# A change to a kernel

A Trainium2 kernel in Tile for eight cores. Each change is traced through the code before it is run; then its result is given, and at the end why.

## The inputs

From the reference program:

~~~python
D_MODEL = 1024
BATCH = 1
SEQ = 1024
DEPTH = 1
HEAD_DIM = 64
H_GROUP = D_MODEL // 128
W_GROUP = H_GROUP * HEAD_DIM
N_GROUPS = 3
D_MIX = N_GROUPS * W_GROUP
D_IN = N_GROUPS * 4 * W_GROUP + H_GROUP
CHUNK = 64
N_LEFT_CHUNKS = 8
BAND = (N_LEFT_CHUNKS + 1) * CHUNK
REL_CLIP = 128
Q_BLOCK = 128
EPS = 1e-6
kernel_name = "hymba_style_sb_chunk_fox_hybrid"
_drawn_inputs = setup_float32
def setup_float32(seed: int = 0) -> dict:
    key = jax.random.key(0)
    ks = jax.random.split(key, 10)
    f32 = jnp.float32
    x = jax.random.normal(ks[0], (BATCH, SEQ, D_MODEL), f32)
    norm_g = 1.0 + 0.02 * jax.random.normal(ks[1], (DEPTH, D_MODEL), f32)
    w_in = jax.random.normal(ks[2], (DEPTH, D_MODEL, D_IN), f32) * D_MODEL ** -0.5
    b_forget = 3.0 + 0.5 * jax.random.normal(ks[3], (DEPTH, H_GROUP), f32)
    q_norm_ch = 1.0 + 0.02 * jax.random.normal(ks[4], (DEPTH, HEAD_DIM), f32)
    k_norm_ch = 1.0 + 0.02 * jax.random.normal(ks[5], (DEPTH, HEAD_DIM), f32)
    q_norm_fox = 1.0 + 0.02 * jax.random.normal(ks[6], (DEPTH, HEAD_DIM), f32)
    k_norm_fox = 1.0 + 0.02 * jax.random.normal(ks[7], (DEPTH, HEAD_DIM), f32)
    rel_bias = 0.5 * jax.random.normal(ks[8], (DEPTH, H_GROUP, 2 * REL_CLIP + 1), f32)
    w_out = jax.random.normal(ks[9], (DEPTH, D_MIX, D_MODEL), f32) * D_MIX ** -0.5
    return {"x": x, "norm_g": norm_g, "w_in": w_in, "b_forget": b_forget,
            "q_norm_ch": q_norm_ch, "k_norm_ch": k_norm_ch,
            "q_norm_fox": q_norm_fox, "k_norm_fox": k_norm_fox,
            "rel_bias": rel_bias, "w_out": w_out}
def setup_float32(seed=0):
    import zlib
    import numpy as np
    out = dict(_drawn_inputs(seed))
    spreads = {}
    factors = {'norm_g': 6.671,
     'q_norm_ch': 8.0,
     'k_norm_ch': 8.0,
     'q_norm_fox': 8.0,
     'k_norm_fox': 8.0,
     'rel_bias': 3.834}
    for name, (base, spread) in spreads.items():
        noise = np.random.default_rng([zlib.crc32(name.encode()), seed]).standard_normal(out[name].shape)
        drawn = base * np.exp(spread * noise) if base else spread * noise
        out[name] = __import__('jax').numpy.asarray(drawn.astype(out[name].dtype))
    for name, factor in factors.items():
        out[name] = (out[name] * factor).astype(out[name].dtype)
    return out
def setup_inputs():
    return {k: jnp.asarray(v).astype(jnp.bfloat16) for k, v in setup_float32(0).items()}
~~~

## The kernel

This version passes the check below.

~~~python
import concourse.bass as bass
import concourse.tile as tile
from concourse import mybir
from concourse import replica_groups as rgs
BF = mybir.dt.bfloat16
FH = mybir.dt.float16
F32 = mybir.dt.float32
ALU = mybir.AluOpType
ACT = mybir.ActivationFunctionType
AX = mybir.AxisListType
NEG = -1.0e30
def input_shard_spec():
    return {}
def kernel(tc, ins, outs):
    nc = tc.nc
    x, w_in, w_out = ins["x"], ins["w_in"], ins["w_out"]
    out = outs[0]
    pid = nc.partition_id()
    S, D, NB = 1024, 1024, 8
    import contextlib
    with contextlib.ExitStack() as ctx:
        ctx.enter_context(nc.allow_non_contiguous_dma(reason="small strided parameter loads"))
        const = ctx.enter_context(tc.tile_pool(name="const", bufs=1))
        work = ctx.enter_context(tc.tile_pool(name="work", bufs=2))
        ps = ctx.enter_context(tc.tile_pool(name="ps", bufs=6, space=bass.MemoryType.PSUM))
        dram = ctx.enter_context(tc.tile_pool(name="dram", bufs=1, space=bass.MemoryType.DRAM))
        ET = mybir.EngineType
        MAN = {ET.Activation, ET.DVE, ET.PE, ET.Pool}
        ctx.enter_context(tc.manual_schedule(engines=MAN))
        def pst():
            return ps.tile([128, 512], F32, name="ps")
        def ptt(dt):
            return ps.tile([128, 1024], dt, name="pt", tag="pt", bufs=2)
        xall = const.tile([128, NB, D], BF, name="xall")
        xn = [xall[:, b, :] for b in range(NB)]
        wq = const.tile([128, 8, 129], BF, name="wq")
        wn = const.tile([128, 8, 256], BF, name="wn")
        wv = const.tile([128, 8, 384], BF, name="wv")
        def load_x(b, eng):
            eng.dma_start(out=xn[b], in_=x[0, b * 128:(b + 1) * 128, :])
        def load_w(dst, sec, n):
            col = pid * n + sec * 512
            nc.sync.dma_start(out=dst, in_=w_in[0, :, bass.ds(col, n)].rearrange("(k p) c -> p k c", p=128))
        gcol_b = const.tile([128, 8], BF, name="gcol_b")
        rb = const.tile([1, 257], BF, name="rb")
        load_x(0, nc.scalar)
        nc.scalar.dma_start(out=gcol_b[:], in_=ins["norm_g"][0, :].rearrange("(k p) -> p k", p=128))
        load_x(1, nc.scalar)
        load_x(2, nc.scalar)
        load_w(wq[:, :, 0:64], 0, 64)
        load_w(wq[:, :, 64:128], 1, 64)
        load_w(wq[:, :, 128:129], 12, 1)
        bfg_b = const.tile([128, 1], BF, name="bfg_b")
        nc.sync.dma_start(out=bfg_b[:], in_=ins["b_forget"][0:1, bass.ds(pid, 1)].to_broadcast([128, 1]))
        for b in range(3, 8):
            load_x(b, nc.sync)
        nc.sync.dma_start(out=rb[:], in_=ins["rel_bias"][0, bass.ds(pid, 1), :])
        for j, sec in enumerate((4, 5, 8, 9)):
            load_w(wn[:, :, 64 * j:64 * j + 64], sec, 64)
        gn_b = const.tile([128, 3], BF, name="gn_b")
        colv = lambda a: ins[a][0, :].rearrange("(p o) -> p o", o=1)
        nc.sync.dma_start(out=gn_b[0:64, 0:1], in_=colv("q_norm_ch"))
        nc.sync.dma_start(out=gn_b[64:128, 0:1], in_=colv("k_norm_ch"))
        nc.sync.dma_start(out=gn_b[0:64, 1:2], in_=colv("q_norm_fox"))
        nc.sync.dma_start(out=gn_b[0:64, 2:3], in_=colv("k_norm_fox"))
        for g in range(3):
            load_w(wv[:, :, 64 * g:64 * g + 64], 4 * g + 2, 64)
        for g in range(3):
            load_w(wv[:, :, 192 + 64 * g:192 + 64 * g + 64], 4 * g + 3, 64)
        def tri(name, dt, val_on, val_off, op, base, cm, step):
            t = const.tile([128, 128], dt, name=name)
            nc.gpsimd.memset(t[:], val_on)
            nc.gpsimd.affine_select(out=t[:], in_=t[:], pattern=[[step, 128]], compare_op=op,
                                    fill=val_off, base=base, channel_multiplier=cm)
            return t
        idb = tri("idb", BF, 1.0, 0.0, ALU.is_equal, 0, 1, -1)
        mhalf = const.tile([128, 4], F32, name="mhalf")
        nc.gpsimd.memset(mhalf[:], -0.5)
        warm = const.tile([128, 512], BF, name="warm")
        nc.vector.memset(warm[:], 0.0)
        idh = const.tile([128, 128], FH, name="idh")
        nc.vector.tensor_copy(idh[:], idb[:])
        gcol = const.tile([128, 8], F32, name="gcol")
        for _ in range(7):
            p = pst()
            nc.tensor.matmul(p[:], warm[:, 0:128], warm[:], start=True, stop=True)
        hT = const.tile([128, 8, S], BF, name="hT")
        ss = const.tile([128, 8], F32, name="ss")
        rr = const.tile([128, 8], F32, name="rr")
        rh = const.tile([128, 8], F32, name="rh")
        e64 = const.tile([128, 8], F32, name="e64")
        ms = const.tile([128, 8], F32, name="ms")
        def stats(b):
            sq = work.tile([128, D], BF, name="sqx")
            c = slice(b, b + 1)
            nc.scalar.activation(sq[:], xn[b], ACT.Square, accum_out=ss[:, c])
        def stats1(b):
            c = slice(b, b + 1)
            nc.gpsimd.tensor_scalar(ms[:, c], ss[:, c], 1.0 / D, 1e-6, op0=ALU.mult, op1=ALU.add)
            nc.gpsimd.tensor_tensor(rr[:, c], ms[:, c], mhalf[:, 0:1], op=ALU.pow)
        def stats2():
            nc.gpsimd.tensor_scalar(e64[:], ms[:], 64e-6, None, op0=ALU.mult)
            nc.gpsimd.tensor_scalar(rh[:], rr[:], 0.5, None, op0=ALU.mult)
        def xT(b):
            p = ptt(BF)
            for k in range(8):
                nc.tensor.transpose(p[:, k * 128:(k + 1) * 128], xn[b][:, k * 128:(k + 1) * 128], idb[:])
            nc.vector.tensor_copy(hT[:, :, b * 128:(b + 1) * 128], p[:].rearrange("p (k t) -> p k t", k=8))
        wqs = const.tile([128, 8, 129], FH, name="wqs")
        wns = const.tile([128, 8, 256], FH, name="wns")
        wvs = const.tile([128, 8, 384], FH, name="wvs")
        def scale_w(dst, src, ks=range(8), eng=None):
            for k in ks:
                if eng is None:
                    nc.vector.tensor_scalar(dst[:, k, :], src[:, k, :], gcol[:, k:k + 1], None, op0=ALU.mult)
                else:
                    eng.activation(dst[:, k, :], src[:, k, :], ACT.Copy, scale=gcol[:, k:k + 1])
        qk = {n: const.tile([66, S], FH, name=n) for n in ("qS", "kS", "qC", "kC", "qF", "kF")}
        qS, kS, qC, kC, qF, kF = (qk[n] for n in ("qS", "kS", "qC", "kC", "qF", "kF"))
        nS = [const.tile([128, 128], FH, name=f"nS{b}") for b in range(2)]
        fb = const.tile([128, 8], F32, name="fb")
        fl = const.tile([128, 8], F32, name="fl")
        bfg = const.tile([128, 1], F32, name="bfg")
        vv = const.tile([128, 8, 3, 64], BF, name="vv")
        sg = const.tile([128, 8, 192], F32, name="sg")
        pS = {}
        def proj_sb(b):
            p = pst()
            for k in range(8):
                nc.tensor.matmul(p[:, 0:129], hT[:, k, b * 128:(b + 1) * 128], wqs[:, k, :],
                                 start=(k == 0), stop=(k == 7))
            n = work.tile([128, 128], FH, name="nS", bufs=4)
            nc.vector.tensor_scalar(n[:], p[:, 0:128], rr[:, b:b + 1], None, op0=ALU.mult)
            nc.scalar.activation(fb[:, b:b + 1], p[:, 128:129], ACT.Identity, scale=rr[:, b:b + 1], bias=bfg[:])
            pS[b] = n
        def sb_T(b):
            pt = pst()
            pv_ = pt[:].bitcast(FH) if hasattr(pt[:], "bitcast") else pt[:]
            for j in range(2):
                nc.tensor.transpose(pv_[:, j * 128:(j + 1) * 128], pS[b + j][:], idh[:])
            cs = slice(b * 128, (b + 2) * 128)
            nc.vector.tensor_scalar(qS[0:64, cs], pv_[0:64, 0:256], 0.125, None, op0=ALU.mult)
            nc.scalar.activation(kS[0:64, cs], pv_[64:128, 0:256], ACT.Copy)
        pre = const.tile([128, 8], F32, name="fpre")
        zero8 = const.tile([128, 8], F32, name="zero8")
        def fox_scan():
            nc.scalar.activation(fl[:], fb[:], ACT.Softplus, scale=-1.0)
            nc.vector.memset(pre[:, 0:1], 0.0)
            nc.vector.tensor_tensor_scan(pre[:, 1:8], fl[:, 0:7], zero8[:, 0:7], 0.0, op0=ALU.add, op1=ALU.add)
        def fox_cum():
            p = pst()
            nc.tensor.matmul(p[:, 0:8], ucum[:], fl[:], start=True, stop=False)
            nc.tensor.matmul(p[:, 0:8], onesf[:], pre[:], start=False, stop=True)
            nc.vector.tensor_copy(nn[:, :, 258], p[:, 0:8])
            nc.vector.tensor_tensor(nn[:, :, 259], p[:, 0:8], nn[:, :, 258], op=ALU.subtract)
        st = {}
        nn = const.tile([128, 8, 260], FH, name="nn")
        def proj_norm(b):
            p = pst()
            for k in range(8):
                nc.tensor.matmul(p[:, 0:256], hT[:, k, b * 128:(b + 1) * 128], wns[:, k, :],
                                 start=(k == 0), stop=(k == 7))
            sq = work.tile([128, 256], F32, name="sqh")
            nc.scalar.activation(sq[:], p[:, 0:256], ACT.Square)
            st["q", b] = (p, sq)
        def norm_red(b):
            p, sq = st["q", b]
            r = work.tile([128, 8], F32, name="rsh", bufs=4)
            nc.vector.tensor_reduce(r[:, 0:4], sq[:].rearrange("p (g c) -> p g c", g=4), axis=AX.X, op=ALU.add)
            nc.gpsimd.tensor_scalar(r[:, 4:8], r[:, 0:4], e64[:, b:b + 1], None, op0=ALU.add)
            nc.gpsimd.tensor_tensor(r[:, 4:8], r[:, 4:8], mhalf[:], op=ALU.pow)
            st["n", b] = (p, r)
        def norm_mul(b):
            p, r = st["n", b]
            n = nn[:, b, :]
            bc = lambda c: r[:, c:c + 2].unsqueeze(2).to_broadcast([128, 2, 64])
            nc.vector.tensor_tensor(n[:, 0:128].rearrange("p (g c) -> p g c", g=2),
                                    p[:, 0:128].rearrange("p (g c) -> p g c", g=2), bc(4), op=ALU.mult)
            nc.vector.tensor_tensor(n[:, 128:260].rearrange("p (g c) -> p g c", g=2)[:, :, 0:64],
                                    p[:, 128:256].rearrange("p (g c) -> p g c", g=2), bc(6), op=ALU.mult)
        pN = {}
        def norm_T(b):
            n = nn[:, b, :]
            j = b % 2
            if j == 0:
                pN[b // 2] = (ptt(FH), ptt(FH))
            pc, pf = pN[b // 2]
            nc.tensor.transpose(pc[:, j * 128:(j + 1) * 128], n[:, 0:128], idh[:])
            nc.tensor.transpose(pf[0:66, j * 128:(j + 1) * 128], n[:, 128:194], idh[:])
            nc.tensor.transpose(pf[0:66, 256 + j * 128:256 + (j + 1) * 128], n[:, 194:260], idh[:])
        def norm_ev(b):
            pc, pf = pN[b // 2]
            cs = slice((b - 1) * 128, (b + 1) * 128)
            nc.scalar.activation(qC[0:64, cs], pc[0:64, 0:256], ACT.Copy, scale=gn[0:64, 0:1])
            nc.scalar.activation(kC[0:64, cs], pc[64:128, 0:256], ACT.Copy, scale=gn[64:128, 0:1])
            nc.vector.tensor_scalar(qF[:, cs], pf[0:66, 0:256], gn[0:66, 1:2], None, op0=ALU.mult)
            nc.vector.tensor_scalar(kF[:, cs], pf[0:66, 256:512], gn[0:66, 2:3], None, op0=ALU.mult)
        def proj_v(b):
            p = pst()
            for k in range(8):
                nc.tensor.matmul(p[:, 0:384], hT[:, k, b * 128:(b + 1) * 128], wvs[:, k, :],
                                 start=(k == 0), stop=(k == 7))
            nc.vector.tensor_scalar(vv[:, b, :, :].rearrange("p g c -> p (g c)"), p[:, 0:192], rr[:, b:b + 1], None,
                                    op0=ALU.mult)
            gr = work.tile([128, 192], F32, name="gr", bufs=3)
            nc.scalar.activation(gr[:], p[:, 192:384], ACT.Copy, scale=rh[:, b:b + 1])
            st["g", b] = gr
        def gate(b):
            gr = st["g", b]
            th = work.tile([128, 192], F32, name="th")
            nc.scalar.activation(th[:], gr[:], ACT.Tanh)
            nc.vector.scalar_tensor_tensor(sg[:, b, :], th[:], 1.0, gr[:], op0=ALU.add, op1=ALU.mult)
        def c0_of(hf, kb):
            return max(0, kb * 128 - hf * 512)
        nkb = lambda hf: 4 * hf + 4
        lp, ap_ = {}, {}
        for hf in range(2):
            lp[hf] = const.tile([128, nkb(hf), 512], BF, name=f"lp{hf}")
            ap_[hf] = const.tile([128, nkb(hf), 512], BF, name=f"ap{hf}")
        wsb = ap_
        def sb_soft(hf, kb):
            c0 = c0_of(hf, kb)
            p = pst()
            q0 = hf * 512
            nc.tensor.matmul(p[:, c0:512], kS[:, kb * 128:(kb + 1) * 128], qS[:, q0 + c0:q0 + 512],
                             start=True, stop=True)
            nc.scalar.activation(lp[hf][:, kb, c0:512], p[:, c0:512], ACT.Softplus)
            nc.scalar.activation(ap_[hf][:, kb, c0:512], p[:, c0:512], ACT.Softplus, scale=-1.0)
            if kb >= 4 * hf:
                d = lp[hf][:, kb, c0:c0 + 128]
                nc.gpsimd.affine_select(out=d, in_=d, pattern=[[1, 128]], compare_op=ALU.is_gt,
                                        fill=0.0, base=0, channel_multiplier=-1)
        sufs = {hf: const.tile([128, nkb(hf), 512], BF, name=f"suf{hf}") for hf in range(2)}
        def sb_suf(hf, kb):
            if kb == 0:
                return
            ns = sufs[hf]
            c0 = c0_of(hf, kb)
            if kb == nkb(hf) - 1:
                nc.vector.tensor_copy(ns[:, kb, c0:512], lp[hf][:, kb, c0:512])
            else:
                cp = c0_of(hf, kb + 1)
                nc.vector.tensor_tensor(ns[:, kb, cp:512], ns[:, kb + 1, cp:512], lp[hf][:, kb, cp:512], op=ALU.add)
                if cp > c0:
                    nc.vector.tensor_copy(ns[:, kb, c0:cp], lp[hf][:, kb, c0:cp])
        def sb_w(hf, kb):
            last = kb == nkb(hf) - 1
            c0 = c0_of(hf, kb)
            p = pst()
            nc.tensor.matmul(p[:, c0:512], idb[:], ap_[hf][:, kb, c0:512], start=True, stop=False)
            nc.tensor.matmul(p[:, c0:512], ustr[:], lp[hf][:, kb, c0:512], start=False, stop=last)
            if not last:
                cp = c0_of(hf, kb + 1)
                nc.tensor.matmul(p[:, cp:512], onesb[:], sufs[hf][:, kb + 1, cp:512], start=False, stop=True)
            nc.scalar.activation(wsb[hf][:, kb, c0:512], p[:, c0:512], ACT.Exp, scale=-1.0)
            if kb >= 4 * hf:
                d = wsb[hf][:, kb, c0:c0 + 128]
                nc.gpsimd.affine_select(out=d, in_=d, pattern=[[1, 128]], compare_op=ALU.is_gt,
                                        fill=0.0, base=0, channel_multiplier=-1)
        def chunks_of(i, fox):
            if fox:
                return [list(range(c, min(c + 4, i + 1))) for c in range(0, i + 1, 4)]
            lo = max(0, i - 4)
            if i - lo == 4:
                return [[lo], list(range(lo + 1, i + 1))]
            return [list(range(lo, i + 1))]
        def att_z(i, fox):
            kt, qt = (kF, qF) if fox else (kC, qC)
            ch = chunks_of(i, fox)
            m = work.tile([128, 4], F32, name="mx", bufs=6)
            tiles = []
            for ci, bl in enumerate(ch):
                n = len(bl) * 128
                p = pst()
                adds = []
                for j, kb in enumerate(bl):
                    d = i - kb
                    cs = slice(j * 128, (j + 1) * 128)
                    if fox:
                        if d == 0:
                            adds.append((cs, idb[:], mc_qk[:]))
                    elif d == 1:
                        adds.append((slice(j * 128, (j + 2) * 128), idh[:], bb[:]))
                    elif d == 0 and j == 0:
                        adds.append((cs, idh[:], bb[:, 128:256]))
                    elif d == 4:
                        adds.append((cs, idb[:], mh4[:]))
                nc.tensor.matmul(p[:, 0:n], qt[:, i * 128:(i + 1) * 128], kt[:, bl[0] * 128:bl[0] * 128 + n],
                                 start=True, stop=not adds)
                for ai, (cs, l, r) in enumerate(adds):
                    nc.tensor.matmul(p[:, cs], l, r, start=False, stop=ai == len(adds) - 1)
                nc.vector.tensor_reduce(m[:, ci:ci + 1], p[:, 0:n], axis=AX.X, op=ALU.max, negate=True)
                tiles.append((p, n))
            if len(ch) == 2:
                nc.vector.tensor_tensor(m[:, 0:1], m[:, 0:1], m[:, 1:2], op=ALU.min)
            st[i, fox] = (m, tiles)
        den = const.tile([128, 8, 2], F32, name="den")
        def att_e(i, fox):
            m, tiles = st[i, fox]
            pr = work.tile([128, 1024], BF, name="pr", bufs=3)
            d = den[:, i, (1 if fox else 0):(2 if fox else 1)]
            o = 0
            for ci, (p, n) in enumerate(tiles):
                acc = d if ci == 0 else m[:, 2:3]
                nc.scalar.activation(pr[:, o:o + n], p[:, 0:n], ACT.Exp, bias=m[:, 0:1], accum_out=acc)
                o += n
            st["e", i, fox] = (pr, o, m, len(tiles))
        def att_t(i, fox):
            pr, o, m, nt = st["e", i, fox]
            d = den[:, i, (1 if fox else 0):(2 if fox else 1)]
            pt = ptt(BF)
            for j in range(o // 128):
                nc.tensor.transpose(pt[:, j * 128:(j + 1) * 128], pr[:, j * 128:(j + 1) * 128], idb[:])
            pT = work.tile([128, 1024], BF, name="pT", bufs=4)
            if fox:
                nc.vector.tensor_copy(pT[:, 0:o], pt[:, 0:o])
            else:
                nc.scalar.activation(pT[:, 0:o], pt[:, 0:o], ACT.Copy)
            if nt == 2:
                nc.vector.tensor_tensor(d, d, m[:, 2:3], op=ALU.add)
            nc.vector.reciprocal(d, d)
            gg = sg[:, i, (128 if fox else 64):(192 if fox else 128)]
            nc.gpsimd.tensor_scalar(gg, gg, d, None, op0=ALU.mult)
            st[i, fox] = pT
        PIECES = [[0, 1, 2, 3], [4, 5], [6, 7]]
        piece_of = {i: (pi, pc.index(i)) for pi, pc in enumerate(PIECES) for i in pc}
        mixed = [const.tile([128, len(pc), 192], BF, name=f"mixed{pi}") for pi, pc in enumerate(PIECES)]
        def pv(i):
            hf = i // 4
            cs = slice((i - 4 * hf) * 128, (i + 1 - 4 * hf) * 128)
            p = pst()
            for kb in range(i + 1):
                nc.tensor.matmul(p[:, 0:64], wsb[hf][:, kb, cs], vv[:, kb, 0, :], start=(kb == 0), stop=(kb == i))
            for fox in (False, True):
                pT = st[i, fox]
                lo = 0 if fox else max(0, i - 4)
                oc = slice(128, 192) if fox else slice(64, 128)
                for kb in range(lo, i + 1):
                    nc.tensor.matmul(p[:, oc], pT[:, (kb - lo) * 128:(kb - lo + 1) * 128],
                                     vv[:, kb, 2 if fox else 1, :], start=(kb == lo), stop=(kb == i))
            pi, j = piece_of[i]
            nc.vector.tensor_tensor(mixed[pi][:, j, :], p[:, 0:192], sg[:, i, :], op=ALU.mult)
        wo = const.tile([128, 12, D], BF, name="wo")
        ng = [8 // len(pc) for pc in PIECES]
        xr = [const.tile([128, 1024 // g], BF, name=f"xr{pi}") for pi, g in enumerate(ng)]
        recv = [const.tile([16 * len(pc), 8, 192], BF, name=f"recv{pi}") for pi, pc in enumerate(PIECES)]
        oall = [xall[:, pc[0]:pc[0] + len(pc), :].rearrange("p a n -> p (a n)").rearrange("p (r f) -> p r f", r=8)
                for pc in PIECES]
        RG = [list(range(8))]
        def late_loads():
            for g in range(3):
                for b2 in range(2):
                    i0 = 3 * b2 + g
                    t0, h = i0 // 2, i0 % 2
                    src = w_out[0, g * 512:(g + 1) * 512, :].rearrange("(a b c) n -> b c a n", b=2, c=64)
                    nc.sync.dma_start(out=wo[h * 64:h * 64 + 64, t0:t0 + 10:3, :], in_=src[b2])
            for pi, pc in enumerate(PIECES):
                w = 1024 // ng[pi]
                n = 16 * len(pc)
                for g in range(ng[pi]):
                    xs = x[0, pc[0] * 128:(pc[-1] + 1) * 128, g * w:(g + 1) * w].rearrange("(m r) f -> r m f", r=8)
                    nc.sync.dma_start(out=xr[pi][g * n:(g + 1) * n, :],
                                      in_=xs[bass.ds(pid, 1)].rearrange("o m f -> (o m) f"))
        def exchange(pi):
            with tc.collective(replica_groups=RG, shared_outs=[recv[pi][:]], sems=1, stream=f"a{pi}") as cc:
                (s0,) = cc.sems
                inc = cc.remote_dma_broadcast_einops(recv[pi][:], mixed[pi][:], remote_sem=s0,
                                                     rearrange="R (p S) b f -> S (b p) R f", sizes={"S": 8})
                cc.wait_inc(s0, inc, acquire=[recv[pi][:]])
        mTs = {}
        def out_T(pi):
            M = 16 * len(PIECES[pi])
            rv = recv[pi][:].rearrange("p r f -> p (r f)")
            mTs[pi] = []
            for h in range(2):
                p = ptt(BF)
                mT = const.tile([128, 6, M], BF, name=f"mT{pi}{h}")
                for t in range(6):
                    c = (6 * h + t) * 128
                    nc.tensor.transpose(p[:, t * M:(t + 1) * M], rv[:, c:c + 128], idb[0:M, 0:M])
                if h == 0:
                    nc.vector.tensor_copy(mT[:].rearrange("p t m -> p (t m)"), p[:, 0:6 * M])
                else:
                    nc.scalar.activation(mT[:].rearrange("p t m -> p (t m)"), p[:, 0:6 * M], ACT.Copy)
                mTs[pi].append(mT)
        def out_proj(pi):
            M = 16 * len(PIECES[pi])
            G, W = ng[pi], 1024 // ng[pi]
            ob = const.tile([128, W], BF, name=f"ob{pi}")
            pp = pst()
            for t in range(12):
                for n in range(G):
                    nc.tensor.matmul(pp[M * n:M * n + M, 0:W], mTs[pi][t // 6][:, t % 6, :], wo[:, t, n * W:(n + 1) * W],
                                     start=(t == 0), stop=(t == 11), tile_position=(0, M * n))
            nc.vector.tensor_tensor(ob[:], pp[:, 0:W], xr[pi][:], op=ALU.add)
            return ob
        def gather(pi, ob):
            with tc.collective(replica_groups=RG, shared_outs=[oall[pi]], sems=1, stream=f"g{pi}") as cc:
                (s1,) = cc.sems
                for arm in tc.SwitchCoreId([ET.Pool], n=128):
                    rank = arm.logical % 8
                    base = arm.logical - rank
                    phys = [rgs.logical_to_physical_core_id(base + r, arm.node_id_4) for r in range(8)]
                    to = rgs.PhysicalAddress.from_phys(phys[0], node_id=arm.node_id_4)
                    masks = [rgs.get_dma_mask_from_physical(p, phys[0]) for p in phys]
                    cc.remote_dma(oall[pi][:, rank, :], ob[:], remote_sem=s1, pid=to.pnc, routing_id=to.rid,
                                  dma_engine_mask=masks[rank])
                    if rank == 0:
                        cc.wait_inc(s1, sum(bin(m).count("1") for m in masks), acquire=[oall[pi]])
            pc = PIECES[pi]
            W = 1024 // ng[pi]
            n = 16 * len(pc)
            for g in range(ng[pi]):
                eng = nc.sync if g % 2 == 0 or pi < 2 else nc.scalar
                eng.dma_start(out=out[0, pc[0] * 128:(pc[-1] + 1) * 128, g * W:(g + 1) * W]
                              .rearrange("(m r) f -> m r f", r=8),
                              in_=oall[pi][g * n:(g + 1) * n, :, :])
        def ctri(t, val_on, val_off, op, base, cm, step):
            nc.gpsimd.memset(t[:], val_on)
            nc.gpsimd.affine_select(out=t[:], in_=t[:], pattern=[[step, 128]], compare_op=op,
                                    fill=val_off, base=base, channel_multiplier=cm)
        ustr = const.tile([128, 128], BF, name="ustr")
        ucum = const.tile([128, 128], F32, name="ucum")
        onesf = const.tile([128, 128], F32, name="onesf")
        onesb = const.tile([128, 128], BF, name="onesb")
        flip = const.tile([128, 128], FH, name="flip")
        mc_qk = const.tile([128, 128], BF, name="mc_qk")
        mh4 = const.tile([128, 128], BF, name="mh4")
        gn = const.tile([128, 3], F32, name="gn")
        rbc = const.tile([1, 1], F32, name="rbc")
        ext = const.tile([1, 512], FH, name="ext")
        extd = dram.tile([1, 512], FH, name="extd")
        tt = const.tile([128, 256], FH, name="tt")
        bb = const.tile([128, 256], FH, name="bb")
        nc.vector.memset(ext[:], 0.0)
        for n in ("qS", "kS", "qC", "kC"):
            nc.vector.memset(qk[n][64:66, :], 0.0)
        build = [
            lambda: ctri(ustr, 1.0, 0.0, ALU.is_gt, 0, 1, -1),
            lambda: ctri(ucum, 1.0 / 64, 0.0, ALU.is_ge, 0, -1, 1),
            lambda: (nc.gpsimd.memset(onesf[:], 1.0 / 64), nc.gpsimd.memset(onesb[:], 1.0)),
            lambda: nc.gpsimd.memset(nn[:, :, 192:194], 64.0),
            lambda: nc.gpsimd.memset(gn[64:66, 1:3], 1.0),
            lambda: ctri(flip, 1.0, 0.0, ALU.is_equal, -127, 1, 1),
            lambda: ctri(mc_qk, 0.0, NEG, ALU.is_ge, 0, 1, -1),
            lambda: (nc.gpsimd.memset(mh4[:], 0.0), nc.gpsimd.memset(mh4[64:128, 0:64], NEG)),
        ]
        def load_bias():
            nc.vector.tensor_copy(rbc[:], rb[:, 256:257])
            nc.vector.tensor_scalar(ext[:, 0:257], rb[:], rbc[:], None, op0=ALU.subtract)
            nc.sync.dma_start(out=extd[:], in_=ext[:])
            e0 = extd[0:1, 1:2]
            nc.sync.dma_start(out=tt[:], in_=bass.AP(tensor=e0.tensor, offset=e0.offset, ap=[[1, 128], [1, 256]]))
        def build_bb():
            p = pst()
            nc.tensor.matmul(p[:, 0:128], tt[:, 128:256], flip[:], start=True, stop=True)
            nc.tensor.matmul(p[:, 128:256], tt[:, 0:128], flip[:], start=True, stop=True)
            nc.vector.tensor_copy(bb[:], p[:, 0:256])
            nc.vector.memset(bb[0:64, 192:256], -60000.0)
        def gains():
            nc.vector.tensor_copy(gn[0:64, 0:2], gn_b[0:64, 0:2])
            nc.vector.tensor_scalar(gn[64:128, 0:1], gn_b[64:128, 0:1], 8.0, None, op0=ALU.mult)
            nc.vector.tensor_scalar(gn[0:64, 2:3], gn_b[0:64, 2:3], 8.0, None, op0=ALU.mult)
        soft0 = [(0, kb) for kb in range(3, -1, -1)]
        soft1 = [(1, kb) for kb in range(7, -1, -1)]
        scr = const.tile([1, 2], F32, name="scr")
        for b in range(4):
            stats(b)
        for b in range(8):
            xT(b)
            stats1(b)
            build[b]()
            if b + 4 < 8:
                stats(b + 4)
            if b == 1:
                nc.vector.tensor_copy(gcol[:], gcol_b[:])
                scale_w(wqs, wq)
                nc.vector.tensor_copy(bfg[:], bfg_b[:])
            if b == 3:
                nc.scalar.activation(scr[:, 0:1], bfg[0:1, :], ACT.Softplus)
            if b >= 2:
                proj_sb(b - 2)
            if b in (5, 7):
                sb_T(b - 5)
        stats2()
        proj_sb(6)
        proj_sb(7)
        scale_w(wns, wn)
        sb_soft(*soft0[0])
        sb_soft(*soft0[1])
        sb_T(4)
        proj_norm(0)
        norm_red(0)
        sb_T(6)
        load_bias()
        late_loads()
        nc.vector.memset(zero8[:], 0.0)
        gains()
        fox_scan()
        sb_suf(*soft0[0])
        sb_suf(*soft0[1])
        proj_norm(1)
        norm_red(1)
        sb_soft(*soft0[2])
        sb_soft(*soft0[3])
        fox_cum()
        pend = [soft0[2], soft0[3]]
        for u in range(2, 11):
            if u < 10:
                norm_mul(u - 2)
            if u < 8:
                proj_norm(u)
            elif u < 10:
                proj_v(u - 8)
            else:
                build_bb()
            if u < 10:
                norm_T(u - 2)
                sb_soft(*soft1[u - 2])
            if u % 2 == 1 and u < 10:
                norm_ev(u - 2)
            if u < 8:
                norm_red(u)
            for h in pend:
                sb_suf(*h)
            pend = [soft1[u - 2]] if u < 10 else []
            if 3 <= u < 7:
                scale_w(wvs, wv, [2 * u - 6, 2 * u - 5])
        nc.scalar.activation(scr[:, 1:2], scr[:, 0:1], ACT.Exp)
        units = [(i, fox) for i in range(8) for fox in (False, True)]
        V = lambda b: (lambda: proj_v(b))
        W = lambda hf, kb: (lambda: sb_w(hf, kb))
        G = lambda b: (lambda: gate(b))
        P = lambda i: (lambda: pv(i))
        X = lambda pi: (lambda: exchange(pi))
        def OM(pi):
            return lambda: gather(pi, out_proj(pi))
        OT = lambda pi: (lambda: out_T(pi))
        fill = {
            0: [G(0), G(1), W(0, 3), W(0, 2), W(0, 1), W(0, 0)],
            1: [V(2)],
            2: [V(3), G(2)],
            3: [P(0), W(1, 7), W(1, 6), W(1, 5), W(1, 4)],
            4: [V(4), G(3)],
            5: [P(1), W(1, 3), W(1, 2)],
            6: [V(5), G(4)],
            7: [P(2), W(1, 1), W(1, 0)],
            8: [V(6), G(5)],
            9: [P(3), X(0)],
            10: [V(7), G(6)],
            11: [P(4), OT(0)],
            12: [OM(0), G(7)],
            13: [P(5), X(1)],
            14: [],
            15: [P(6)],
        }
        att_z(*units[0])
        for u, un in enumerate(units):
            att_e(*un)
            if u + 1 < len(units):
                att_z(*units[u + 1])
            for f in fill[u]:
                f()
            att_t(*un)
        pv(7)
        exchange(2)
        out_T(1)
        OM(1)()
        out_T(2)
        OM(2)()
~~~

## The check

Each version is built for the chip and then run in the instruction-level simulator with its race detector on. The run must end, and the outputs must be finite and agree with the reference within bounds. A version can fail by a data race, a semaphore race, a deadlock, NaN or inf, wrong values, a read of memory that it has not written, or a refusal by the build. The simulator fills memory that was never written with NaN and refuses most reads of bytes that still belong to an earlier tile. Tile gives a tile its slot at its first write; tiles of one tag take their slots in the order in which the code first writes them, while other ready work may be reordered; a deadlock over slots is found when the kernel is built.

## Change 1, to the kernel above

~~~diff
--- before.py
+++ after.py
@@ -311,18 +311,18 @@
             pt = ptt(BF)
             for j in range(o // 128):
                 nc.tensor.transpose(pt[:, j * 128:(j + 1) * 128], pr[:, j * 128:(j + 1) * 128], idb[:])
+            if nt == 2:
+                nc.vector.tensor_tensor(d, d, m[:, 2:3], op=ALU.add)
+            nc.vector.reciprocal(d, d)
+            gg = sg[:, i, (128 if fox else 64):(192 if fox else 128)]
+            nc.gpsimd.tensor_scalar(gg, gg, d, None, op0=ALU.mult)
             pT = work.tile([128, 1024], BF, name="pT", bufs=4)
             if fox:
                 nc.vector.tensor_copy(pT[:, 0:o], pt[:, 0:o])
             else:
                 nc.scalar.activation(pT[:, 0:o], pt[:, 0:o], ACT.Copy)
-            if nt == 2:
-                nc.vector.tensor_tensor(d, d, m[:, 2:3], op=ALU.add)
-            nc.vector.reciprocal(d, d)
-            gg = sg[:, i, (128 if fox else 64):(192 if fox else 128)]
-            nc.gpsimd.tensor_scalar(gg, gg, d, None, op0=ALU.mult)
             st[i, fox] = pT
-        PIECES = [[0, 1, 2, 3], [4, 5], [6, 7]]
+        PIECES = [[4, 5], [6, 7], [2, 3], [0, 1]]
         piece_of = {i: (pi, pc.index(i)) for pi, pc in enumerate(PIECES) for i in pc}
         mixed = [const.tile([128, len(pc), 192], BF, name=f"mixed{pi}") for pi, pc in enumerate(PIECES)]
         def pv(i):
@@ -527,7 +527,7 @@
             if 3 <= u < 7:
                 scale_w(wvs, wv, [2 * u - 6, 2 * u - 5])
         nc.scalar.activation(scr[:, 1:2], scr[:, 0:1], ACT.Exp)
-        units = [(i, fox) for i in range(8) for fox in (False, True)]
+        units = [(i, fox) for i in (4, 5, 6, 7, 3, 2, 1, 0) for fox in (False, True)]
         V = lambda b: (lambda: proj_v(b))
         W = lambda hf, kb: (lambda: sb_w(hf, kb))
         G = lambda b: (lambda: gate(b))
@@ -537,22 +537,22 @@
             return lambda: gather(pi, out_proj(pi))
         OT = lambda pi: (lambda: out_T(pi))
         fill = {
-            0: [G(0), G(1), W(0, 3), W(0, 2), W(0, 1), W(0, 0)],
-            1: [V(2)],
-            2: [V(3), G(2)],
-            3: [P(0), W(1, 7), W(1, 6), W(1, 5), W(1, 4)],
-            4: [V(4), G(3)],
-            5: [P(1), W(1, 3), W(1, 2)],
-            6: [V(5), G(4)],
-            7: [P(2), W(1, 1), W(1, 0)],
-            8: [V(6), G(5)],
-            9: [P(3), X(0)],
-            10: [V(7), G(6)],
-            11: [P(4), OT(0)],
-            12: [OM(0), G(7)],
-            13: [P(5), X(1)],
+            0: [G(0), G(1), W(1, 7), W(1, 6), W(1, 5), W(1, 4), V(2)],
+            1: [V(3), G(2), W(1, 3), W(1, 2)],
+            2: [V(4), G(3), W(1, 1), W(1, 0)],
+            3: [V(5), P(4), G(4)],
+            4: [V(6), G(5)],
+            5: [P(5), X(0), V(7), G(6)],
+            6: [W(0, 3), W(0, 2), G(7)],
+            7: [P(6), W(0, 1), W(0, 0)],
+            8: [OT(0)],
+            9: [P(7), X(1), OM(0)],
+            10: [],
+            11: [P(3), OT(1)],
+            12: [OM(1)],
+            13: [P(2), X(2)],
             14: [],
-            15: [P(6)],
+            15: [P(1)],
         }
         att_z(*units[0])
         for u, un in enumerate(units):
@@ -562,9 +562,9 @@
             for f in fill[u]:
                 f()
             att_t(*un)
-        pv(7)
-        exchange(2)
-        out_T(1)
-        OM(1)()
+        pv(0)
+        exchange(3)
         out_T(2)
         OM(2)()
+        out_T(3)
+        OM(3)()
~~~

### Trace

1. The diff, hunk by hunk.
- `att_t`: the den add, `nc.vector.reciprocal(d, d)` and the Pool multiply on `gg` (a slice of `sg`) move ahead of the `pT` evacuation. Touches `den`, `m`, `sg`, `pt`, `pT`.
- `PIECES`: three pieces become four of two blocks. Touches `mixed`, `xr`, `recv`, `oall`, `mT`, `ob`, and the streams `a0..a3` and `g0..g3`.
- `units`: block order becomes 4, 5, 6, 7, 3, 2, 1, 0.
- `fill`: new placement of V, G, W, P, X, OT and OM. Touches `vv`, `gr`, `sg`, `wsb`, `pT` and the PSUM tags `ps` and `pt`.
- Tail: `pv(0)`, `exchange(3)`, then pieces 2 and 3 are projected and gathered.

2. `att_t` reorder. Does any moved line need something written after it? `d` is written by `att_e` through `accum_out=acc`, and `m[:, 2:3]` by the second chunk's `accum_out`. Both precede `att_t` in the text. The transposes read only `pr` and `idb`. Neither `pT` copy reads `d` or `gg`. For these operands the move is neutral. `gg` still needs a previous writer, namely `gate(i)`, which is taken up in step 7.

3. Four pieces: shapes. Each piece has two blocks, so `ng` = 4, W = 256 and M = 32.
- `recv` is [32, 8, 192].
- `out_T` transposes [32, 128] slices with `idb[0:32, 0:32]` and fills 6·32 = 192 columns of `pt`.
- `out_proj` writes rows 0, 32, 64 and 96 with `tile_position=(0, M * n)`. The Trainium skill's TensorE page puts column tiles at output start partitions 0/32/64/96, so these starts are legal. Each group covers its own quadrant, and the PSUM page makes the `first_mm` clearing regional per bank and quadrant, so the four groups do not clear each other.
- `oall` is `xall[:, 4:6]`, `[:, 6:8]`, `[:, 2:4]` and `[:, 0:2]`: disjoint. The row offsets `pc[0] * 128` agree.

Shapes close.

4. Space. Growth per partition: `mixed` totals 3072 B before and after. `xr` is 512+256+256 = 1024 elements before and 4·256 = 1024 after. `ob` is likewise unchanged. `mT` has M sum 128 before and after. `recv` gains one slot of 8·192·2 = 3072 B. A rough total is about 195 KiB: `xall` and `hT` 32 KiB, `wo` 24 KiB, `lp`, `ap_` and `sufs` 36 KiB, `qk` 12 KiB, weights about 24 KiB, work about 25 KiB, the rest about 42 KiB. That leaves over 10 KiB below the 208 KiB usable, so it closes.

5. Inputs of the attention units under the new order. Unit 0 is (4, False): `chunks_of(4, False)` gives [[0], [1, 2, 3, 4]], two PSUM tiles. It needs `kC` for blocks 0..4 and `qC` for block 4. `norm_ev` ran for u = 3, 5, 7, 9, covering blocks 0..7 before the loop, and `build_bb` ran at u = 10. These are written.

PSUM pressure: `att_e` of one unit precedes `att_z` of the next, so at most four `ps` tiles stay with z work, out of 6. Every fill item evacuates its own tile. No slot cycle appears.

`pT` (4 slots): at u = 3, (4,F), (4,T) and (5,F) are live, then `P(4)` precedes the fourth write. At u = 5, blocks 5's two and (6,F) are live before `P(5)`. At u = 9, (7,F), (7,T) and (3,F) are live before `P(7)`. It closes.

`gr` (3 slots): after the prologue 0 and 1 are live. G(0) and G(1) come before V(2). At u = 3, 4 and 5 are live until G(4). It closes.

6. Inputs of `pv` other than `sg`. `P(4)` at u = 3 reads `wsb[1][:, 0..4]`. W(1,7) to W(1,0) lie in fills 0, 1 and 2, so they are written. `vv[:, 0..4]` comes from V(0), V(1) in the prologue and V(2), V(3), V(4) in fills 0, 1 and 2. `P(5)` at u = 5 needs V(5) from u = 3. `P(7)` at u = 9 needs V(7) from u = 5. `P(3)` at u = 11 needs W(0,3..0) from u = 6 and 7. All closed.

7. Who writes `sg`, and when? The only writer before use is `gate(b)`: `nc.vector.scalar_tensor_tensor(sg[:, b, :], th[:], 1.0, gr[:], ...)`. `att_t(i, fox)` then does `nc.gpsimd.tensor_scalar(gg, gg, d, None, op0=ALU.mult)` on `sg[:, i, 64:128]` or `sg[:, i, 128:192]`.

Before the change, unit 0 was block 0 and `fill[0]` began with G(0), so the gate came first. Block 1 at u = 2 had G(1) from u = 0, and block 2 at u = 4 had G(2) from u = 2.

After the change:
- u = 0: `fill[0]` is G(0), G(1), four W, V(2). `att_t(4, False)` follows and reads `sg[:, 4, 64:128]`. G(4) has not been issued.
- u = 1: `fill[1]` has V(3), G(2). `att_t(4, True)` reads `sg[:, 4, 128:192]`. Still no G(4).
- u = 2: V(4), G(3). `att_t(5, False)` reads `sg[:, 5, 64:128]`; G(5) comes at u = 4.
- u = 3: `[V(5), P(4), G(4)]`. `P(4)` reads `sg[:, 4, :]` for `mixed[0]`, and only then does G(4) write it.

Could the dependency tracker make the Pool read wait for the later gate? Tile follows the accesses in the order traced, so the later gate becomes a write after that read, not its producer. Even `gr` for block 4 does not exist at u = 0, since V(4) is at u = 2. `sg` has its slot through gate(0) and gate(1), which write `sg[:, 0, :]` and `sg[:, 1, :]` only. The block 4 columns are bytes no instruction has written.

8. Is it the same for the later blocks? Block 6: `att_t(6, False)` at u = 4 has G(5) in that fill; G(6) is at u = 5, after the first read. Block 7: (7, False) is u = 6, with G(7) in `fill[6]` before `att_t`, so it is in time. Blocks 3, 2, 1, 0 have their gates long before. So blocks 4, 5 and 6 are at fault, and the first is the very first unit.

9. Collective order: X(0) at u = 5, OT(0) at 8, X(1) then OM(0) at 9, OT(1) at 11, OM(1) at 12, X(2) at 13, and X(3) in the tail. Each exchange follows the `pv` of both of its blocks: `P(4)`, `P(5)` before X(0); `P(6)`, `P(7)` before X(1); `P(3)`, `P(2)` before X(2); `P(1)`, `pv(0)` before X(3). Every core runs the same sequence, so no wait lacks its sender in the printed lines.

10. Weighing. Space, shapes, slots and collectives show no refusal or cycle. The certain fault, on every schedule, is the Pool multiply of `att_t(4, False)`, reading `sg[:, 4, 64:128]` before `gate(4)` has written it. Those bytes hold the fill for unwritten memory, NaN, which would also go on into `mixed[0]` through `P(4)`. The forecast is a read of never-written memory; NaN in an output is the second form in which the same fault could be reported.

Verdict before the run: it reads memory that it has not written, or goes out of bounds (chance of passing: 2 in 100).

### Result

The version read memory that it had not written, or went out of bounds.

~~~text
concourse.bass_interp.WorkerFailure: Worker process crashed during simulation: 1 (exit code 1), 2 (exit code 1), 3 (exit code 1), 4 (exit code 1), 5 (exit code 1), 6 (exit code 1), 7 (exit code 1), 8 (exit code 1)
Worker 1 raised RuntimeError: Attempt to read data for sbuf tensor sg_195 (id: 38) accessed memory that's uninitialized
(The other workers' errors are in this exception's `raised`, and on stderr.)
~~~

## Trying a fix

Step 7 found it: `sg_195` is the tile `sg`, first read unwritten at `sg[:, 4, 64:128]` by unit 0's Pool multiply. Step 8's blocks 5 and 6 share the slip. `proj_v` and `gate` of blocks 4, 5 and 6 must precede the first `att_t` of each block.

~~~diff
--- before.py
+++ after.py
@@ -538,10 +538,10 @@
         OT = lambda pi: (lambda: out_T(pi))
         fill = {
-            0: [G(0), G(1), W(1, 7), W(1, 6), W(1, 5), W(1, 4), V(2)],
+            0: [G(0), G(1), V(4), G(4), W(1, 7), W(1, 6), W(1, 5), W(1, 4), V(2)],
             1: [V(3), G(2), W(1, 3), W(1, 2)],
-            2: [V(4), G(3), W(1, 1), W(1, 0)],
-            3: [V(5), P(4), G(4)],
-            4: [V(6), G(5)],
-            5: [P(5), X(0), V(7), G(6)],
+            2: [V(5), G(5), G(3), W(1, 1), W(1, 0)],
+            3: [P(4)],
+            4: [V(6), G(6)],
+            5: [P(5), X(0), V(7)],
             6: [W(0, 3), W(0, 2), G(7)],
             7: [P(6), W(0, 1), W(0, 0)],
~~~

Gates 4, 5, 6 and 7 now stand in fills 0, 2, 4 and 6, each before its block's first `att_t`. The `gr` order becomes 0, 1, 4, 2, 3, 5, 6, 7, and each write from the fourth on follows the gate of the tile three before it. Every `pv` still finds its `vv` blocks. No space is added. The remaining risk is the four-piece exchange and gather, which the early stop hid. Chance of passing: 88 in 100.

The patched version passed the check.

The run confirms that the reordered fills pass with the four pieces and the new block order in place. It says nothing of a chip, where the patched version was not run. "must precede the first `att_t` of each block" is too strong: only the multiply on `gg` needs the gate, and it could stand later, before `pv`. The patch cures the fault. It gives up the later places of V(4), V(5), G(4), G(5) and G(6), so unit 0's multiply now waits for block 4's projection and gate.

## Why change 1 failed

The rule, that the bytes of `sg` need a writer before the Pool multiply reads them, comes from the message. In the first kernel the fills protected the in-place multiply: G(0) stood before `att_t(0, False)`, and G(1) and G(2) came two units early.

A chip would be harmed, by the code (not run): `P(4)` would use leftover bytes. For block 5 the late gate would overwrite both scaled slices before `P(5)`, so the division by `den` is lost. For block 6 that happens to `sg[:, 6, 64:128]`.

The trace in hindsight. Step 7 decided it, by following `sg` from `gate(b)` to the first unit's multiply, and step 8 extended it to blocks 5 and 6. The recounts hold: `recv` grows by 8·192·2 = 3072 B, `xr` and `ob` stay at 1024 elements each, and `mT` stays at an M sum of 128. The patched version keeps the four pieces and the block order, which bears out steps 3, 4 and 9 in the simulator. The NaN in `mixed[0]` of step 10 was not reached: the run stopped at the first unwritten read.

To carry over. When the order of work units changes and fill work is rescheduled by hand, list for each in-place update the step that first writes its slice, and check that this step precedes the update for every unit, starting with the one that now comes first, and not only the later consumer.
